# A change to a kernel

A Trainium2 kernel in raw Bass. Each change is traced through the code before it is run; then its result is given, and at the end why.

## The inputs

From the reference program:

~~~python
D_MODEL = 1024
BATCH = 1
SEQ = 512
DEPTH = 1
HEAD_DIM = 64
RWKV_WIDTH = D_MODEL // 2
RWKV_HEADS = RWKV_WIDTH // HEAD_DIM
DECAY_LORA = 64
ICLR_LORA = 64
RWKV_GN_EPS = 64e-5
NSA_WIDTH = D_MODEL // 4
NSA_HEADS = NSA_WIDTH // HEAD_DIM
N_BRANCH = 3
CMP_BLOCK = 32
CMP_STRIDE = 16
SEL_BLOCK = 64
SEL_TOPK = 16
WINDOW = 512
MEM_LEN = 256
MEM_WIDTH = D_MODEL // 4
MEM_HEADS = 4
MEM_HEAD_DIM = MEM_WIDTH // MEM_HEADS
MIX_WIDTH = RWKV_WIDTH + NSA_WIDTH + MEM_WIDTH
ROPE_THETA = 500000.0
ROPE_DIM = HEAD_DIM // 4
Q_BLOCK = 128
NORM_EPS = 1e-6
NEG_INF = -1e30
FORCE_SCORE = 1e4
RWKV_SIZES = (RWKV_WIDTH, RWKV_WIDTH, RWKV_WIDTH, RWKV_WIDTH, DECAY_LORA, ICLR_LORA)
NSA_SIZES = (NSA_WIDTH, NSA_WIDTH, NSA_HEADS * N_BRANCH) + (HEAD_DIM,) * 6
MEM_SIZES = (MEM_WIDTH, MEM_WIDTH)
RWKV_COLS = sum(RWKV_SIZES)
NSA_COLS = sum(NSA_SIZES)
MEM_COLS = sum(MEM_SIZES)
IN_COLS = RWKV_COLS + NSA_COLS + MEM_COLS
DEPTH_2 = 2
CHUNK = 64
QBLOCK = 128
EPS = 1e-6
SB_DH = 64
def setup_inputs(seed=0):
    out = dict(first_inputs(seed))
    for name, value in second_inputs(seed + 1).items():
        if name != "x":
            out[name + "_2"] = value
    return out
def setup_inputs(seed=0):
    import zlib
    import numpy as np
    out = dict(_drawn_inputs(seed))
    spreads = {}
    factors = {'rwkv_w_up': 8.0,
     'rwkv_k_k': 3.803,
     'rwkv_ln_w': 3.191,
     'rwkv_ln_b': 6.769,
     'nsa_gate_b': 4.463,
     'nsa_out_g': 2.962,
     'mem_out_g': 2.835,
     'ev_norm_2': 3.02,
     'diff_lq1_2': 8.0,
     'diff_subln_2': 5.265,
     'mla_g_cq_2': 8.0,
     'mla_g_ckv_2': 8.0,
     'od_norm_2': 6.231,
     'xa_norm_2': 8.0,
     'xa_mem_norm_2': 8.0,
     'final_norm_2': 2.845}
    for name, (base, spread) in spreads.items():
        noise = np.random.default_rng([zlib.crc32(name.encode()), seed]).standard_normal(out[name].shape)
        drawn = base * np.exp(spread * noise) if base else spread * noise
        out[name] = jnp.asarray(drawn.astype(out[name].dtype))
    for name, factor in factors.items():
        out[name] = (out[name] * factor).astype(out[name].dtype)
    return out
~~~

## The kernel

This version passes the check below. Parts that the changes do not touch are left out, as marked.

~~~python
from contextlib import ExitStack
from itertools import zip_longest
import concourse.bass as bass
from concourse import mybir
F32 = mybir.dt.float32
F32R = mybir.dt.float32r
ALU = mybir.AluOpType
ACT = mybir.ActivationFunctionType
AX = mybir.AxisListType.X
P = 128
T = 512
ND = 8
DECAY_C = 0.6065306597126334
NEG = -1e30
LAMBDA_INIT = 0.8 - 0.6
PCOLS = [
    ("norm_in_g", 8), ("mu", 17), ("w0", 4), ("a0h", 4), ("k_k", 4), ("k_a", 4), ("r_k", 4), ("ln_w", 4), ("ln_b", 4),
    ("nsa_out_g", 2), ("mem_norm_g", 8), ("mem_out_g", 2), ("norm_final_g", 8), ("pos", 32), ("ev_norm", 8),
    ("subln", 1), ("g_cq", 2), ("g_ckv", 1), ("od_norm", 8), ("xa_norm0", 8), ("xa_norm1", 8), ("xa_mem0", 8),
    ("xa_mem1", 8), ("mlp_norm0", 8), ("mlp_norm1", 8), ("final_norm", 8), ("lqk", 4), ("gate_b", 12), ("eps6", 1),
    ("gneps", 1), ("one", 1),
]
CCOLS = [("ident", 128), ("ones", 128), ("blk", 128), ("ntri", 128), ("nones", 128), ("causal", 128),
         ("rot_n", 128), ("rot_m", 128), ("sbm", 128)]
def offsets(cols):
    at, out = 0, {}
    for name, n in cols:
        out[name] = (at, n)
        at += n
    return out, at
POFF, PN = offsets(PCOLS)
COFF, CN = offsets(CCOLS)
class Counts:
    def __init__(self, sems, banks):
        self.sems, self.banks = sems, banks
        self.at, self.release = {}, {}
    def begin(self, counting):
        self.counting = counting
        self.n = dict.fromkeys(self.sems, 0)
        self.holder, self.prev, self.where = {}, {}, {}
        self.turn = 0
        self.units = [] if counting else self.units
        self.unit_n = {"pe": 0, "dve": 0, "act": 0}
        self.table = None
    def tell(self, eng, *key, frees=None):
        self.n[eng] += 1
        self.at[eng, key] = self.n[eng]
        if frees is not None:
            self.release[frees] = (eng, key)
        return self.sems[eng], 1
    def also(self, eng, *key):
        self.at[eng, key] = self.n[eng]
    def done(self, eng, *key):
        return self.sems[eng], 0 if self.counting else self.at[eng, key]
    def own(self, eng):
        return self.sems[eng], self.n[eng]
    def sent(self, name):
        self.n[name] += 16
        return self.sems[name], 16
    def landed(self, name, times):
        return self.sems[name], 16 * times
    def ring(self, *which):
        self.which, self.turn = which, 0
    def take(self, *key, bank=None):
        if bank is None:
            bank = self.which[self.turn % len(self.which)]
            self.turn += 1
        self.prev[key], self.holder[bank], self.where[key] = self.holder.get(bank), key, bank
        return self.banks[bank]
    def clear(self, *key):
        prev = self.prev[key]
        if prev is None or self.counting:
            return self.sems["pe"], 0
        return self.done(self.release[prev][0], *self.release[prev][1])
    def bank(self, *key):
        return self.banks[self.where[key]]
    def unit(self, name, u):
        n = self.unit_n["pe"]
        self.unit_n["pe"] += 1
        if self.counting:
            self.units.append((name, u))
        return n
    def next_unit(self, eng):
        n = self.unit_n[eng]
        self.unit_n[eng] += 1
        return n
class Counting:
    def __getattr__(self, name):
        return self.take
    def take(self, *args, **kwargs):
        return self
class Memory:
    pass
def weave(*lanes):
    lanes = list(lanes)
    while lanes:
        for lane in list(lanes):
            if next(lane, "end") == "end":
                lanes.remove(lane)
def chain(*streams):
    for s in streams:
        yield from s
def r3(ap, n):
    return ap.rearrange("p (j q) -> p j q", j=n)
def wide(ap, n):
    return ap.unsqueeze(1).to_broadcast([128, n, ap.shape[1]])
def mm(pe, out, lhsT, rhs, start, stop):
    return pe.matmul(out, lhsT, rhs, start=start, stop=stop, skip_group_check=True)
def tr(pe, M, out, in_):
    n = in_.shape[0]
    return pe.transpose(out, in_, M.C("ident")[0:n, 0:n])
def round_unit(K, M, a, u):
    a.wait_ge(*K.landed(f"raw{u % 4}", u // 4 + 1))
    if u >= 3:
        a.wait_ge(*K.done("pe", "unit", u - 3))
    a.activation(M.wr[u % 3][:, 0:1024], M.raw[u % 4], ACT.Copy).then_inc(*K.tell("act", "hi", u))
def rest_unit(K, M, v, u):
    w = M.wr[u % 3]
    v.wait_ge(*K.done("act", "hi", u))
    v.tensor_tensor(w[:, 1024:2048], M.raw[u % 4], w[:, 0:1024].bitcast(F32),
                    ALU.subtract).then_inc(*K.tell("dve", "lo", u))
def weight_hi(K, M, a):
    u = K.next_unit("act") + 1
    if u < len(K.units):
        round_unit(K, M, a, u)
def weight_lo(K, M, v):
    u = K.next_unit("dve") + 1
    if u < len(K.units):
        rest_unit(K, M, v, u)
def dense(K, M, pe, key, name, unit, hi, lo, nk=8, m=(0, 128), n=T, wk=0, fresh=None, same=None, last=True):
    u = K.unit(name, unit) if same is None else same
    w = M.wr[u % 3]
    b = K.take(*key)
    out = b[0:m[1] - m[0], 0:n]
    pe.wait_ge(*K.clear(*key))
    pe.wait_ge(*K.done("dve", "lo", u))
    for k in range(nk):
        w_hi = w[:, (wk + k) * 128 + m[0]:(wk + k) * 128 + m[1]]
        w_lo = w[:, 1024 + (wk + k) * 128 + m[0]:1024 + (wk + k) * 128 + m[1]]
        if fresh is not None:
            pe.wait_ge(*K.done("dve", *fresh, "lo", k))
        mm(pe, out, w_hi, hi[k], k == 0, False)
        mm(pe, out, w_hi, lo[k], False, False)
        done = mm(pe, out, w_lo, hi[k], False, k == nk - 1)
    done.then_inc(*K.tell("pe", *key))
    if last:
        K.also("pe", "unit", u)
    return u
def split_hi(K, M, a, name, i, src, hi, gcol, width=T):
    a.activation(hi, src, ACT.Copy, scale=gcol).then_inc(*K.tell("act", *name, "hi", i))
def split_lo(K, M, v, name, i, src, hi, lo, gcol):
    v.wait_ge(*K.done("act", *name, "hi", i))
    v.scalar_tensor_tensor(out=lo, in0=src, scalar=gcol, in1=hi.bitcast(F32), op0=ALU.mult,
                           op1=ALU.subtract).then_inc(*K.tell("dve", *name, "lo", i))
def square(K, a, name, i, src, acc, tmp, scale=1.0):
    if i >= 3:
        a.wait_ge(*K.done("dve", *name, "sum", i - 2))
    a.activation(tmp[i % 2] if i else acc, src, ACT.Square, scale=scale).then_inc(*K.tell("act", *name, "sq", i))
def add_square(K, v, name, i, acc, tmp):
    v.wait_ge(*K.done("act", *name, "sq", i))
    if i:
        v.wait_ge(*K.own("dve"))
        v.tensor_tensor(acc, acc, tmp[i % 2], ALU.add).then_inc(*K.tell("dve", *name, "sum", i))
def stats_tensor(K, M, pe, name, acc, n=T, last=7, ones="ones"):
    b = K.take(*name, "ss")
    pe.wait_ge(*K.clear(*name, "ss"))
    if last:
        pe.wait_ge(*K.done("dve", *name, "sum", last))
    else:
        pe.wait_ge(*K.done("act", *name, "sq", 0))
    mm(pe, b[:, 0:n], M.C(ones), acc, True, True).then_inc(*K.tell("pe", *name, "ss"))
def log_table(K, a):
    if K.table != "log":
        a.preload_act_table_set("natural_log_exp_and_others")
    K.table = "log"
def rsqrt(K, a, name, dst, src, scale, bias, frees):
    log_table(K, a)
    a.activation(dst, src, ACT.Ln, bias=bias, scale=scale).then_inc(*K.tell("act", *name, "ln", frees=frees))
    a.wait_ge(*K.own("act"))
    a.activation(dst, dst, ACT.Exp, scale=-0.5).then_inc(*K.tell("act", *name, "R"))
def stats_scalar(K, M, a, name, R, d, n=T):
    a.wait_ge(*K.done("pe", *name, "ss"))
    rsqrt(K, a, name, R, K.bank(*name, "ss")[:, 0:n], 1.0 / d, M.PV("eps6"), (*name, "ss"))
def tanh(K, a, out, in_, scale=1.0, bias=0.0):
    K.table = "exp"
    return a.activation(out, in_, ACT.Tanh, scale=scale, bias=bias)
def evac(K, M, v, key, dst, R, m=128):
    v.wait_ge(*K.done("pe", *key))
    v.wait_ge(*K.own("dve"))
    v.tensor_tensor(dst, K.bank(*key)[0:m, 0:dst.shape[1]], R, ALU.mult).then_inc(
        *K.tell("dve", *key, frees=key))
def turn_tensor(K, M, pe, key, src, m=128):
    b = K.take(*key, "t")
    pe.wait_ge(*K.clear(*key, "t"))
    pe.wait_ge(*K.done("dve", *key))
    for j in range(4):
        done = tr(pe, M, b[:, j * m:j * m + m], src[0:m, j * 128:j * 128 + 128])
    done.then_inc(*K.tell("pe", *key, "t"))
def turn_scalar(K, a, key, dst, m=128):
    a.wait_ge(*K.done("pe", *key, "t"))
    a.activation(dst, K.bank(*key, "t")[:, 0:4 * m], ACT.Copy).then_inc(
        *K.tell("act", *key, "t", frees=(*key, "t")))
class Item:
    def __init__(self, i, nk, prods, outs, gate=None):
        self.i, self.nk, self.prods, self.outs, self.gate = i, nk, prods, outs, gate
class Heads:
    def __init__(self, key, items, scale, ready, values, pr, pt, st, diag=None, first=True):
        self.key, self.items, self.scale, self.ready, self.values = key, items, scale, ready, values
        self.pr, self.pt, self.st, self.diag, self.first = pr, pt, st, diag, first
        self.heads = range(len(items[0].prods))
    def place(self, tiles, n, hh):
        nk = self.items[n].nk
        if len(self.heads) * nk <= T:
            return tiles[n % 2][0][:, hh * nk:hh * nk + nk]
        return tiles[n % 2][hh][:, 0:nk]
    def banks(self, n):
        return [self.heads] if len(self.heads) * self.items[n].nk <= T else [[hh] for hh in self.heads]
def head_tensor(K, M, pe, h):
    end = len(h.items)
    for step in range(end + 2):
        n = step
        if n < end:
            item = h.items[n]
            if n == 0:
                for w in h.ready:
                    pe.wait_ge(*K.done(*w))
            for hh in h.heads:
                K.take(*h.key, "s", n, hh)
                pe.wait_ge(*K.clear(*h.key, "s", n, hh))
            for hh in h.heads:
                for m, (l, r) in enumerate(item.prods[hh]):
                    done = mm(pe, K.bank(*h.key, "s", n, hh)[:, 0:item.nk], l, r, m == 0,
                              m == len(item.prods[hh]) - 1)
            done.then_inc(*K.tell("pe", *h.key, "s", n))
        n = step - 2
        if n >= 0:
            item = h.items[n]
            if n == 0:
# ... lines 239 to 322 left out
                    *K.tell("act", *h.key, "pt", n, frees=(*h.key, "t", n, g)))
        yield
def silu_scalar(K, a, key, src, tmp):
    a.wait_ge(*K.done("dve", *key))
    tanh(K, a, tmp, src, scale=0.5).then_inc(*K.tell("act", *key, "th"))
def silu_vector(K, v, key, src, tmp):
    v.wait_ge(*K.done("act", *key, "th"))
    v.tensor_scalar(tmp, tmp, 1.0, 0.5, ALU.add, ALU.mult).then_inc(*K.tell("dve", *key, "sg"))
    v.wait_ge(*K.own("dve"))
    v.tensor_tensor(src, tmp, src, ALU.mult).then_inc(*K.tell("dve", *key, "silu"))
def block_norm_tensor(K, M, pe, key, sq):
    b = K.take(*key, "bn")
    pe.wait_ge(*K.clear(*key, "bn"))
    pe.wait_ge(*K.done("act", *key, "bsq"))
    mm(pe, b, M.C("blk"), sq, True, True).then_inc(*K.tell("pe", *key, "bn"))
def block_norm_square(K, a, key, y, sq):
    a.activation(sq, y, ACT.Square).then_inc(*K.tell("act", *key, "bsq"))
def block_norm_scalar(K, M, a, key, sq):
    a.wait_ge(*K.done("pe", *key, "bn"))
    rsqrt(K, a, (*key, "bn"), sq, K.bank(*key, "bn"), 1.0 / 64, M.PV("eps6"), (*key, "bn"))
def block_norm_vector(K, v, key, y, gcol, sq, gate):
    v.wait_ge(*K.done("act", *key, "bn", "R"))
    v.scalar_tensor_tensor(out=y, in0=y, scalar=gcol, in1=sq, op0=ALU.mult, op1=ALU.mult).then_inc(
        *K.tell("dve", *key, "bnm"))
    v.wait_ge(*K.own("dve"))
    v.tensor_tensor(y, y, gate, ALU.mult).then_inc(*K.tell("dve", *key, "Y"))
def memory_split_scalar(K, M, a, name, mem, gname, hi, acc, tmp, which=range(ND)):
    for i in which:
        a.wait_ge(*K.landed(f"mem{i}", name[1] + 1))
        split_hi(K, M, a, name, i, mem[i], hi[i], M.PV(gname, i))
        square(K, a, name, i, mem[i], acc, tmp)
def memory_split_vector(K, M, v, name, mem, gname, hi, lo, acc, tmp, which=range(ND)):
    for i in which:
        split_lo(K, M, v, name, i, mem[i], hi[i], lo[i], M.PV(gname, i))
        add_square(K, v, name, i, acc, tmp)
def memory_tensor(K, M, pe, name, wname, n, hi, lo, acc, tmp):
    first = True
    for a in range(0, n, 2):
        for u in (a, a + 1):
            dense(K, M, pe, (*name, "k", u), wname, u, hi, lo, n=256, fresh=name if first else None)
            if first:
                stats_tensor(K, M, pe, name, acc, 256)
            first = False
            yield
        for u in (a, a + 1):
            dense(K, M, pe, (*name, "v", u), wname, n + u, hi, lo, n=256)
            yield
            b = K.take(*name, "vt", u)
            pe.wait_ge(*K.clear(*name, "vt", u))
            pe.wait_ge(*K.done("dve", *name, "v", u))
            for mt in range(2):
                done = tr(pe, M, b[:, mt * 128:mt * 128 + 128], tmp[u % 2][:, mt * 128:mt * 128 + 128])
            done.then_inc(*K.tell("pe", *name, "vt", u))
def memory_vector(K, M, v, name, n, kap, R, tmp):
    for a in range(0, n, 2):
        for u in (a, a + 1):
            weight_lo(K, M, v)
            if u == 0:
                v.wait_ge(*K.done("act", *name, "R"))
            evac(K, M, v, (*name, "k", u), kap(u), R)
            yield
        for u in (a, a + 1):
            weight_lo(K, M, v)
            if u >= 2:
                v.wait_ge(*K.done("pe", *name, "vt", u - 2))
            evac(K, M, v, (*name, "v", u), tmp[u % 2][:, 0:256], R)
            yield
def memory_scalar(K, M, a, name, n, vap, R):
    first = True
    for a0 in range(0, n, 2):
        for u in (a0, a0 + 1):
            weight_hi(K, M, a)
            if first:
                stats_scalar(K, M, a, name, R, 1024, 256)
            first = False
            yield
        for u in (a0, a0 + 1):
            weight_hi(K, M, a)
            yield
            b = K.bank(*name, "vt", u)
            a.wait_ge(*K.done("pe", *name, "vt", u))
            a.activation(vap(0, u), b[:, 0:128], ACT.Copy).then_inc(*K.tell("act", *name, "vt0", u))
            a.activation(vap(1, u), b[:, 128:256], ACT.Copy).then_inc(
                *K.tell("act", *name, "vt", u, frees=(*name, "vt", u)))
N0, M0 = ("n", 0), ("m", 0)
def start_tensor(K, M, pe):
    pe.wait_ge(*K.landed("cst", 2))
    b = K.take("lam")
    pe.wait_ge(*K.done("dve", "lqk"))
    mm(pe, b[:, 0:2], M.C("ones")[0:64, :], M.ls[0:64, 0:2], True, True).then_inc(*K.tell("pe", "lam"))
def start_vector(K, M, v):
    g = M.first
    v.wait_ge(*K.landed("cst", 2))
    for i in range(ND):
        split_lo(K, M, v, N0, i, M.X[i], M.hi[0][i], M.lo[0][i], M.PV("norm_in_g", i))
        if i == 1:
            rest_unit(K, M, v, 0)
        add_square(K, v, N0, i, g.x_acc, g.x_tmp)
        if i == 1:
            l4 = M.PV("lqk", 0, 4)
            v.tensor_tensor(M.ls[:, 0:2], l4[:, 0:2], l4[:, 2:4], ALU.mult).then_inc(*K.tell("dve", "lqk"))
    v.tensor_scalar(M.omm, M.PV("mu", 0, 17), -1.0, 1.0, ALU.mult, ALU.add).then_inc(*K.tell("dve", "omm"))
    v.tensor_scalar(M.w0h, M.PV("w0", 0, 4), 0.5, None, ALU.mult).then_inc(*K.tell("dve", "w0h"))
    v.tensor_scalar(M.a0h, M.PV("a0h", 0, 4), 0.5, None, ALU.mult).then_inc(*K.tell("dve", "a0h"))
    v.tensor_scalar(M.ls[:, 5:6], M.PV("subln"), 1.0 - LAMBDA_INIT, None, ALU.mult).then_inc(*K.tell("dve", "sub"))
    v.tensor_tensor(M.two, M.PV("norm_final_g", 0, 8), M.PV("ev_norm", 0, 8), ALU.mult).then_inc(*K.tell("dve", "two"))
def start_scalar(K, M, a):
    g = M.first
    a.wait_ge(*K.landed("cst", 2))
    for i in range(ND):
        a.wait_ge(*K.landed(f"x{i}", 1))
        split_hi(K, M, a, N0, i, M.X[i], M.hi[0][i], M.PV("norm_in_g", i))
        if i == 1:
            round_unit(K, M, a, 0)
        square(K, a, N0, i, M.X[i], g.x_acc, g.x_tmp)
def first_memory_tensor(K, M, pe):
    g = M.first
    yield
    yield
    yield from memory_tensor(K, M, pe, M0, "w_mem_kv", 2, g.mem_hi, g.mem_lo, g.mem_acc, g.mem_vtmp)
def first_memory_vector(K, M, v):
    g = M.first
    for part in (range(4), range(4, ND)):
        memory_split_vector(K, M, v, M0, g.mem, "mem_norm_g", g.mem_hi, g.mem_lo, g.mem_acc, g.mem_tmp, part)
        yield
    yield from memory_vector(K, M, v, M0, 2, g.kap, g.mem_R, g.mem_vtmp)
def first_memory_scalar(K, M, a):
    g = M.first
    for part in (range(4), range(4, ND)):
        memory_split_scalar(K, M, a, M0, g.mem, "mem_norm_g", g.mem_hi, g.mem_acc, g.mem_tmp, part)
        yield
    yield from memory_scalar(K, M, a, M0, 2, g.vap, g.mem_R)
def shifted_vector(K, M, v, key, mu, raw_t, dst):
    evac(K, M, v, key, raw_t, M.first.R)
    v.wait_ge(*K.own("dve"))
    v.tensor_scalar(dst, raw_t, M.omm[:, mu:mu + 1], None, ALU.mult).then_inc(*K.tell("dve", *key, "omm"))
    v.wait_ge(*K.own("dve"))
    v.scalar_tensor_tensor(out=dst[:, 1:T], in0=raw_t[:, 0:T - 1], scalar=M.PV("mu", mu), in1=dst[:, 1:T],
                           op0=ALU.mult, op1=ALU.add).then_inc(*K.tell("dve", *key, "mix"))
def lora_tensor(K, M, pe):
    g = M.first
    dense(K, M, pe, ("wd",), "w_in", 29, M.hi[0], M.lo[0], fresh=N0)
    stats_tensor(K, M, pe, N0, g.x_acc)
def lora_vector(K, M, v):
    g = M.first
    weight_lo(K, M, v)
    v.wait_ge(*K.done("act", *N0, "R"))
    shifted_vector(K, M, v, ("wd",), 16, g.rt, g.wdad)
    v.wait_ge(*K.done("act", "lam"))
    v.tensor_tensor(M.ls[:, 4:5], M.ls[:, 3:4], M.ls[:, 2:3], ALU.subtract).then_inc(*K.tell("dve", "lam0"))
    v.wait_ge(*K.own("dve"))
    v.tensor_scalar(M.ls[:, 4:5], M.ls[:, 4:5], LAMBDA_INIT, None, ALU.subtract).then_inc(*K.tell("dve", "lam"))
def lora_scalar(K, M, a):
    g = M.first
    weight_hi(K, M, a)
    stats_scalar(K, M, a, N0, g.R, 1024)
    a.wait_ge(*K.done("pe", "lam"))
    a.activation(M.ls[:, 2:4], K.bank("lam")[:, 0:2], ACT.Exp).then_inc(*K.tell("act", "lam", frees=("lam",)))
    a.wait_ge(*K.done("dve", "wd", "mix"))
    tanh(K, a, g.wdad[0:64, :], g.wdad[0:64, :]).then_inc(*K.tell("act", "wd"))
def half(x):
    return slice(x * 64, x * 64 + 64)
def masks_vector(K, M, v):
    v.wait_ge(*K.landed("rm", 3))
    for tile in M.lm2:
        masks = r3(tile, 4)
        v.tensor_copy(masks[64:128, :, 0:64], masks[64:128, :, 64:128]).then_inc(*K.tell("dve", "masks"))
    v.wait_ge(*K.own("dve"))
    for q in range(2):
        v.tensor_copy(M.first.eye[half(q), :], M.C("ident")[half(q), half(q)]).then_inc(*K.tell("dve", "eye"))
QUARTERS = [(c, h, q) for c in range(4) for h in range(2) for q in range(2)]
def inverse_tensor(K, M, pe, k, L):
    for c in range(4):
        for h in range(2):
            K.take(*k, "s4", c, h)
            pe.wait_ge(*K.clear(*k, "s4", c, h))
        if c == 0:
            pe.wait_ge(*K.done("dve", *k, "bh"))
        for z, src in enumerate((L.k, L.a)):
            for h in range(2):
                done = mm(pe, K.bank(*k, "s4", c, h)[:, z * 256:z * 256 + 256],
                          src[half(h), c * 128:c * 128 + 128], L.KR(c)[half(h), :], z == 0, True)
        done.then_inc(*K.tell("pe", *k, "s4", c))
        if c % 2:
            yield
    for h in range(2):
        K.take(*k, "ti", h)
        pe.wait_ge(*K.clear(*k, "ti", h))
    for c, h, q in QUARTERS:
        at = c * 128 + q * 64
        done = mm(pe, K.bank(*k, "ti", h)[half(q), c * 64:c * 64 + 64], L.KR(c, 0)[half(h), half(q)],
                  L.a[half(h), at:at + 64], c == 0, True)
    done.then_inc(*K.tell("pe", *k, "ti"))
    yield
    for l in range(1, 6):
        b = K.take(*k, "X", l)
        pe.wait_ge(*K.clear(*k, "X", l))
        pe.wait_ge(*K.done("dve", *k, "T", l - 1))
        for c in range(4):
            done = tr(pe, M, b[:, c * 128:c * 128 + 128], L.T[:, c * 128:c * 128 + 128])
        done.then_inc(*K.tell("pe", *k, "X", l))
        for q in range(2):
            K.take(*k, "z", l, q)
            pe.wait_ge(*K.clear(*k, "z", l, q))
        for c, h, q in QUARTERS:
            done = mm(pe, K.bank(*k, "z", l, q)[half(h), c * 64:c * 64 + 64],
                      L.S4[c][h][half(q), 256 + q * 64:320 + q * 64],
                      L.T[half(q), c * 128 + h * 64:c * 128 + h * 64 + 64], c == 0, True)
        done.then_inc(*K.tell("pe", *k, "z", l))
        yield
        for h in range(2):
            K.take(*k, "t", l, h)
            pe.wait_ge(*K.clear(*k, "t", l, h))
        pe.wait_ge(*K.done("act", *k, "X", l))
        pe.wait_ge(*K.done("dve", *k, "z", l))
        for c, h, q in QUARTERS:
            if l < 5 or q == 0:
                done = mm(pe, K.bank(*k, "t", l, h)[half(q), c * 64:c * 64 + 64],
                          L.Xt[half(h), c * 128 + q * 64:c * 128 + q * 64 + 64],
                          L.Z[half(h), q * 256 + c * 64:q * 256 + c * 64 + 64], c == 0, True)
        done.then_inc(*K.tell("pe", *k, "t", l))
        if l < 5:
            yield
    for h in range(2):
        K.take(*k, "th", h)
        pe.wait_ge(*K.clear(*k, "th", h))
    for c, h, q in QUARTERS:
        at = c * 128 + q * 64
        done = mm(pe, K.bank(*k, "th", h)[half(h), at:at + 64], L.Xt[half(h), at:at + 64],
                  L.Z[half(h), q * 256 + c * 64:q * 256 + c * 64 + 64], c == 0 and q == 0, True)
    done.then_inc(*K.tell("pe", *k, "th"))
# ... lines 554 to 906 left out
def rope_tensor(K, M, pe, key, rot, src, made):
    b = K.take(*key, "rot")
    pe.wait_ge(*K.clear(*key, "rot"))
    pe.wait_ge(*made)
    mm(pe, b, M.C(rot), src, True, True).then_inc(*K.tell("pe", *key, "rot"))
def rope_vector(K, v, key, src, dst, cos, sin, tmp, made=None):
    if made is not None:
        v.wait_ge(*made)
    v.wait_ge(*K.done("pe", *key, "rot"))
    v.wait_ge(*K.own("dve"))
    v.tensor_tensor(dst, src, cos, ALU.mult).then_inc(*K.tell("dve", *key, "cos"))
    v.tensor_tensor(tmp, K.bank(*key, "rot"), sin, ALU.mult).then_inc(
        *K.tell("dve", *key, "sin", frees=(*key, "rot")))
    v.wait_ge(*K.own("dve"))
    v.tensor_tensor(dst, dst, tmp, ALU.add).then_inc(*K.tell("dve", *key, "rope"))
# ... lines 922 to 937 left out
    before = None
# ... lines 939 to 947 left out
        before = (key,), "rot_n", src, K.done("dve", key)
# ... lines 949 to 987 left out
    before = None
# ... lines 989 to 999 left out
        before = (key,), src, dst
# ... lines 1001 to 1140 left out
def mem_heads(M, z):
    s = M.memh
    rows = [slice(0, 64), slice(64, 128)]
    items = [Item(i, 256, [[(s.q[hp, i * 128:i * 128 + 128], M.first.kap(z)[hp, :])] for hp in rows],
                  [[(("memo", z), hp.start, lambda j, hp=hp: M.first.vap(j, z)[:, hp])] for hp in rows])
             for i in range(4)]
    return Heads(("memh", z), items, 0.125, [("dve", "mq", z)], [("act", *M0, "vt", 1)], s.pr, s.pt, s.st)
# ... lines 1148 to 1188 left out
def both(x, y):
    for _ in zip_longest(x, y):
        yield
def first_layer(rwkv, nsa, heads, memory, mem, then=()):
    weave(chain(rwkv(0), rwkv(1)),
          chain(both(chain(nsa(), heads(0), heads(1)), chain(memory(), mem(0), mem(1))), then, both(rwkv(2), rwkv(3))))
def widen(K, *banks):
    K.ring(*banks)
    yield from ()
def split_scalar(K, M, a, name, layer, hi):
    for i in range(ND):
        a.wait_ge(*K.done("dve", "Y", layer, i) if (layer, i) in M.by_dve else K.done("act", "Y", layer, i))
        a.activation(hi[i], M.Y[i], ACT.Copy).then_inc(*K.tell("act", *name, "hi", i))
def split_vector(K, M, v, name, hi, lo):
    for i in range(ND):
        v.wait_ge(*K.done("act", *name, "hi", i))
        v.tensor_tensor(lo[i], M.Y[i], hi[i].bitcast(F32), ALU.subtract).then_inc(*K.tell("dve", *name, "lo", i))
class Next:
    def __init__(self, name, gname, hi, lo):
        self.name, self.gname, self.hi, self.lo = name, gname, hi, lo
def residual_tensor(K, M, pe, key, wname, u0, hi, lo, fresh=None):
    for u in range(ND):
        dense(K, M, pe, (*key, u), wname, u0 + u, hi, lo, fresh=fresh if u == 0 else None)
def residual_vector(K, M, v, key, nxt=None, squares=None):
    for u in range(ND):
        weight_lo(K, M, v)
        v.wait_ge(*K.done("pe", *key, u))
        v.tensor_tensor(M.X[u], M.X[u], K.bank(*key, u), ALU.add).then_inc(*K.tell("dve", *key, u, frees=(*key, u)))
        if nxt is not None:
            split_lo(K, M, v, nxt.name, u, M.X[u], nxt.hi[u], nxt.lo[u], M.PV(nxt.gname, u))
            add_square(K, v, nxt.name, u, M.acc, M.sq)
        if squares is not None:
            add_square(K, v, squares, u, M.acc, M.sq)
def residual_scalar(K, M, a, key, nxt=None, squares=None):
# ... lines 1223 to 1231 left out
FIN, EV = ("fin", 0), ("n", 1)
def between_tensor(K, M, pe):
    stats_tensor(K, M, pe, FIN, M.acc)
    stats_tensor(K, M, pe, EV, M.between.acc)
def between_vector(K, M, v):
    g = M.between
    for u in range(ND):
        weight_lo(K, M, v)
        v.wait_ge(*K.done("pe", "r0", u))
        v.tensor_tensor(M.X[u], M.X[u], K.bank("r0", u), ALU.add).then_inc(*K.tell("dve", "r0", u, frees=("r0", u)))
        split_lo(K, M, v, EV, u, M.X[u], M.hi[1][u], M.lo[1][u], M.two[:, u:u + 1])
        add_square(K, v, EV, u, g.acc, g.sq)
        add_square(K, v, FIN, u, M.acc, M.sq)
def factors_vector(K, M, v):
    g = M.between
    v.wait_ge(*K.done("act", *FIN, "R"))
    v.wait_ge(*K.done("pe", *EV, "ss"))
    v.tensor_tensor(g.t, K.bank(*EV, "ss"), g.R, ALU.mult).then_inc(*K.tell("dve", *EV, "t1", frees=(*EV, "ss")))
    v.wait_ge(*K.own("dve"))
    v.tensor_tensor(g.t, g.t, g.R, ALU.mult).then_inc(*K.tell("dve", *EV, "t2"))
    v.wait_ge(*K.done("act", *EV, "r"))
    v.tensor_tensor(M.R, g.t, g.R, ALU.mult).then_inc(*K.tell("dve", *EV, "R"))
def between_scalar(K, M, a):
    g = M.between
    for u in range(ND):
        weight_hi(K, M, a)
        a.wait_ge(*K.done("dve", "r0", u))
        split_hi(K, M, a, EV, u, M.X[u], M.hi[1][u], M.two[:, u:u + 1])
        square(K, a, EV, u, M.X[u], g.acc, g.sq, M.PV("norm_final_g", u))
        square(K, a, FIN, u, M.X[u], M.acc, M.sq)
def factors_scalar(K, M, a):
    g = M.between
    stats_scalar(K, M, a, FIN, g.R, 1024)
    a.wait_ge(*K.done("dve", *EV, "t2"))
    a.activation(g.t, g.t, ACT.Ln, bias=M.PV("eps6"), scale=1.0 / 1024).then_inc(*K.tell("act", *EV, "ln"))
    a.wait_ge(*K.own("act"))
    a.activation(g.t, g.t, ACT.Exp, scale=-0.5).then_inc(*K.tell("act", *EV, "r"))
def scale_vector(K, M, v, name, gname, i, R):
    v.scalar_tensor_tensor(out=M.X[i], in0=M.X[i], scalar=M.PV(gname, i), in1=R, op0=ALU.mult,
                           op1=ALU.mult).then_inc(*K.tell("dve", *name, "x", i))
def project(K, M, v, key, dst):
    weight_lo(K, M, v)
    if key == ("kr",):
        factors_vector(K, M, v)
    evac(K, M, v, key, dst, M.R)
# ... lines 1277 to 1400 left out
MQ, MK = ("mlq",), ("mlk",)
def low_tensor(K, M, pe, name, n):
    stats_tensor(K, M, pe, name, M.acc, last=n - 1)
# ... lines 1404 to 1413 left out
    stats_tensor(K, M, pe, MQ, M.acc, last=1)
# ... lines 1415 to 1417 left out
    stats_tensor(K, M, pe, MK, M.acc, last=0)
# ... lines 1419 to 1445 left out
def low_vector(K, M, v, name, n, gname, c, hi, lo):
    v.wait_ge(*K.done("act", *name, "R"))
    for i in range(n):
        v.scalar_tensor_tensor(out=c[i], in0=c[i], scalar=M.PV(gname, i), in1=M.even.R, op0=ALU.mult,
                               op1=ALU.mult).then_inc(*K.tell("dve", *name, "c", i))
    for i in range(n):
        v.wait_ge(*K.done("act", *name, "hi", i))
        v.tensor_tensor(lo[i], c[i], hi[i].bitcast(F32), ALU.subtract).then_inc(*K.tell("dve", *name, "lo", i))
# ... lines 1454 to 1484 left out
def low_scalar(K, M, a, name, n, d, c, hi):
    stats_scalar(K, M, a, name, M.even.R, d)
    for i in range(n):
        a.wait_ge(*K.done("dve", *name, "c", i))
        a.activation(hi[i], c[i], ACT.Copy).then_inc(*K.tell("act", *name, "hi", i))
# ... lines 1490 to 1541 left out
def mla_head_tensor(K, M, pe, h, L):
    K.take("mlo", h, bank=L.bank)
    yield from head_tensor(K, M, pe, mla_head(M, h, L))
def mla_head_vector(K, M, v, h, L):
    yield from head_vector(K, M, v, mla_head(M, h, L))
def mla_head_scalar(K, M, a, h, L):
    for n, _ in enumerate(head_scalar(K, M, a, mla_head(M, h, L))):
        if n == 5:
            a.wait_ge(*K.done("pe", "ml", h, "pv", 3))
            a.activation(M.Y[4 + h], K.bank("mlo", h), ACT.Copy).then_inc(*K.tell("act", "Y", 1, 4 + h, frees=("mlo", h)))
        yield
def even_layer(M, mla, head, diff):
    A, B, C = M.even.lanes
    weave(chain(mla(), head(0, A), head(1, A)), chain(diff(0, B), diff(2, B), head(2, B)),
          chain(diff(1, C), diff(3, C), head(3, C)))
def idle(n):
    for _ in range(n):
        yield
def cross_head(M, n, h, L):
    s = M.cross
    items = [Item(i, 256, [[(M.Y[2 * h + z][:, i * 128:i * 128 + 128], s.kap(2 * h + z)) for z in range(2)]],
                  [[(("xo", n, h, z), 0, lambda j, z=z: s.vap(j, 2 * h + z)) for z in range(2)]]) for i in range(4)]
    return Heads(("xh", n, h), items, 1.0 / 16, [("dve", "xq", n, h, 1), ("dve", "m", n + 1, "k", 2 * h + 1)],
                 [("act", "m", n + 1, "vt", 2 * h + 1)], [[x] for x in L.pr], [[x] for x in L.pt], L.st)
def queries_tensor(K, M, pe, n, h, r, fresh=None):
    for z in range(2):
        dense(K, M, pe, ("xq", n, h, z), f"wq{n}", 2 * h + z, M.hi[r], M.lo[r], fresh=fresh if z == 0 else None)
        if fresh is not None and z == 0:
            stats_tensor(K, M, pe, fresh, M.acc)
def queries_vector(K, M, v, n, h, fresh=None):
    for z in range(2):
        weight_lo(K, M, v)
        if fresh is not None and z == 0:
            v.wait_ge(*K.done("act", *fresh, "R"))
        evac(K, M, v, ("xq", n, h, z), M.Y[2 * h + z], M.R)
def queries_scalar(K, M, a, n, h, fresh=None):
    for z in range(2):
        weight_hi(K, M, a)
        if fresh is not None and z == 0:
            stats_scalar(K, M, a, fresh, M.R, 1024)
def cross_tensor(K, M, pe, n, h, L, r):
    if h >= 2:
        queries_tensor(K, M, pe, n, h, r)
        yield
    for z in range(2):
        K.take("xo", n, h, z, bank=L.banks[z])
    yield from head_tensor(K, M, pe, cross_head(M, n, h, L))
def cross_vector(K, M, v, n, h, L):
    if h >= 2:
        queries_vector(K, M, v, n, h)
        yield
    yield from head_vector(K, M, v, cross_head(M, n, h, L))
# ... lines 1594 to 1604 left out
def keys_tensor(K, M, pe, n, r):
    s = M.cross
    queries_tensor(K, M, pe, n, 0, r, ("n", 2 + 3 * n))
    yield
    queries_tensor(K, M, pe, n, 1, r)
    yield
    yield from memory_tensor(K, M, pe, ("m", n + 1), f"wkv{n}", 8, M.mem_hi[1 - r], M.mem_lo[1 - r], s.acc, s.vtmp)
def keys_vector(K, M, v, n, r):
    s = M.cross
    queries_vector(K, M, v, n, 0, ("n", 2 + 3 * n))
    yield
    memory_split_vector(K, M, v, ("m", n + 1), s.mem, f"xa_mem{n}", M.mem_hi[1 - r], M.mem_lo[1 - r], s.acc, s.sq)
    queries_vector(K, M, v, n, 1)
    yield
    yield from memory_vector(K, M, v, ("m", n + 1), 8, s.kap, s.R, s.vtmp)
def keys_scalar(K, M, a, n, r):
    s = M.cross
    queries_scalar(K, M, a, n, 0, ("n", 2 + 3 * n))
    yield
    memory_split_scalar(K, M, a, ("m", n + 1), s.mem, f"xa_mem{n}", M.mem_hi[1 - r], s.acc, s.sq)
    queries_scalar(K, M, a, n, 1)
    yield
    yield from memory_scalar(K, M, a, ("m", n + 1), 8, s.vap, s.R)
def cross_layer(M, keys, head):
    A, B = M.cross.lanes
    weave(keys(), chain(idle(7), head(0, A), head(2, A)), chain(idle(11), head(1, B), head(3, B)))
def mlp_tensor(K, M, pe, n, r):
    name = ("n", 3 + 3 * n)
    for q in range(4):
        for u in range(ND):
            dense(K, M, pe, ("up", n, q, u), f"w1{n}", q * 8 + u, M.hi[r], M.lo[r],
                  fresh=name if q == 0 and u == 0 else None)
            if q == 0 and u == 0:
                stats_tensor(K, M, pe, name, M.acc)
        residual_tensor(K, M, pe, ("dn", n, q), f"w2{n}", q * 8, M.hi[1 - r], M.lo[1 - r], ("h", n, q))
def mlp_vector(K, M, v, n, r, nxt, squares=None):
# ... lines 1641 to 1655 left out
def mlp_scalar(K, M, a, n, r, nxt, squares=None):
# ... lines 1657 to 1671 left out
OD = ("n", 4)
def sb_parts(L, hh, j):
    tile, o = {3: (L.w[hh], 384), 1: (L.w[hh], 0), 2: (L.w[2], hh * 256), 0: (L.w[3 + hh], 0)}[j]
    return tile[:, o:o + T - j * 128]
# ... lines 1676 to 1791 left out
                            pattern=[[1, 128]], channel_multiplier=-1).then_inc(*K.tell("pool", *k, "sp", j, hh))
        yield
        yield
    yield
def sb_layer(M, sb):
    A, B, C = M.sb.lanes
    weave(chain(sb(0, A), sb(3, A), sb(6, A)), chain(idle(4), sb(1, B), sb(4, B), sb(7, B)),
          chain(idle(8), sb(2, C), sb(5, C)))
def tensor_program(K, M, pe):
    K.ring(*range(6))
    lora_tensor(K, M, pe)
    start_tensor(K, M, pe)
    first_layer(lambda i: rwkv_tensor(K, M, pe, i, M.rwkv[i]), lambda: nsa_tensor(K, M, pe),
                lambda z: nsa_heads_tensor(K, M, pe, z), lambda: first_memory_tensor(K, M, pe),
                lambda z: mem_heads_tensor(K, M, pe, z),
                widen(K, *range(8)))
    K.ring(*range(8))
    residual_tensor(K, M, pe, ("r0",), "w_out", 0, M.hi[0], M.lo[0], ("y", 0))
    K.ring(*range(5))
    even_layer(M, lambda: mla_tensor(K, M, pe), lambda h, L: mla_head_tensor(K, M, pe, h, L),
               lambda h, L: diff_tensor(K, M, pe, h, L))
    K.ring(*range(8))
    residual_tensor(K, M, pe, ("r1",), "ev_w_out", 0, M.hi[1], M.lo[1], ("y", 1))
    for n, r in ((0, 0), (1, 0)):
        K.ring(*range(4))
        cross_layer(M, lambda: keys_tensor(K, M, pe, n, r), lambda h, L: cross_tensor(K, M, pe, n, h, L, r))
        K.ring(*range(8))
        residual_tensor(K, M, pe, ("rx", n), f"wo{n}", 0, M.hi[r], M.lo[r], ("y", 2 + 3 * n))
        mlp_tensor(K, M, pe, n, 1 - r)
        if n == 0:
            sb_layer(M, lambda z, L: sb_tensor(K, M, pe, z, L, 1))
            residual_tensor(K, M, pe, ("r4",), "sb_w_out", 0, M.hi[1], M.lo[1], ("y", 4))
    stats_tensor(K, M, pe, ("fin", 1), M.acc)
def vector_program(K, M, v):
    start_vector(K, M, v)
    lora_vector(K, M, v)
    first_layer(lambda i: rwkv_vector(K, M, v, i, M.rwkv[i]), lambda: nsa_vector(K, M, v),
                lambda z: nsa_heads_vector(K, M, v, z), lambda: first_memory_vector(K, M, v),
                lambda z: mem_heads_vector(K, M, v, z))
    split_vector(K, M, v, ("y", 0), M.hi[0], M.lo[0])
    for i in range(ND):
        v.wait_ge(*K.landed(f"x{i}", 2))
    between_vector(K, M, v)
    even_layer(M, lambda: mla_vector(K, M, v), lambda h, L: mla_head_vector(K, M, v, h, L),
               lambda h, L: diff_vector(K, M, v, h, L))
    split_vector(K, M, v, ("y", 1), M.hi[1], M.lo[1])
    residual_vector(K, M, v, ("r1",), Next(("n", 2), "xa_norm0", M.hi[0], M.lo[0]))
    for n in range(2):
        cross_layer(M, lambda: keys_vector(K, M, v, n, 0), lambda h, L: cross_vector(K, M, v, n, h, L))
        split_vector(K, M, v, ("y", 2 + 3 * n), M.hi[0], M.lo[0])
        residual_vector(K, M, v, ("rx", n), Next(("n", 3 + 3 * n), f"mlp_norm{n}", M.hi[1], M.lo[1]))
        if n == 0:
            mlp_vector(K, M, v, n, 1, Next(OD, "od_norm", M.hi[1], M.lo[1]))
            sb_layer(M, lambda z, L: sb_vector(K, M, v, z, L))
            split_vector(K, M, v, ("y", 4), M.hi[1], M.lo[1])
            residual_vector(K, M, v, ("r4",), Next(("n", 5), "xa_norm1", M.hi[0], M.lo[0]))
        else:
            mlp_vector(K, M, v, n, 1, None, ("fin", 1))
    v.wait_ge(*K.done("act", "fin", 1, "R"))
    for i in range(ND):
        scale_vector(K, M, v, ("fin", 1), "final_norm", i, M.R)
def scalar_program(K, M, a):
    start_scalar(K, M, a)
    lora_scalar(K, M, a)
    first_layer(lambda i: rwkv_scalar(K, M, a, i, M.rwkv[i]), lambda: nsa_scalar(K, M, a),
                lambda z: nsa_heads_scalar(K, M, a, z), lambda: first_memory_scalar(K, M, a),
                lambda z: mem_heads_scalar(K, M, a, z))
    split_scalar(K, M, a, ("y", 0), 0, M.hi[0])
    between_scalar(K, M, a)
    even_layer(M, lambda: mla_scalar(K, M, a), lambda h, L: mla_head_scalar(K, M, a, h, L),
               lambda h, L: diff_scalar(K, M, a, h, L))
    split_scalar(K, M, a, ("y", 1), 1, M.hi[1])
    residual_scalar(K, M, a, ("r1",), Next(("n", 2), "xa_norm0", M.hi[0], M.lo[0]))
    for n in range(2):
        cross_layer(M, lambda: keys_scalar(K, M, a, n, 0), lambda h, L: cross_scalar(K, M, a, n, h, L))
        split_scalar(K, M, a, ("y", 2 + 3 * n), 2 + 3 * n, M.hi[0])
        residual_scalar(K, M, a, ("rx", n), Next(("n", 3 + 3 * n), f"mlp_norm{n}", M.hi[1], M.lo[1]))
        if n == 0:
            mlp_scalar(K, M, a, n, 1, Next(OD, "od_norm", M.hi[1], M.lo[1]))
            sb_layer(M, lambda z, L: sb_scalar(K, M, a, z, L))
            split_scalar(K, M, a, ("y", 4), 4, M.hi[1])
            residual_scalar(K, M, a, ("r4",), Next(("n", 5), "xa_norm1", M.hi[0], M.lo[0]))
        else:
            mlp_scalar(K, M, a, n, 1, None, ("fin", 1))
    stats_scalar(K, M, a, ("fin", 1), M.R, 1024)
def pool_program(K, M, g):
    sb_layer(M, lambda z, L: sb_pool(K, g, z, L))
def load(K, s, name, dst, src):
    s.dma_start(dst, src).then_inc(*K.sent(name))
def sync_program(K, M, s, dram):
    load(K, s, "cst", M.pv, dram["pvec"])
    for n, (name, u) in enumerate(K.units):
        if n >= 4:
            s.wait_ge(*K.done("dve", "lo", n - 4))
        if n == 0:
            load(K, s, "x0", M.X[0], dram["xT"][0])
        load(K, s, f"raw{n % 4}", M.raw[n % 4], dram[name][u])
        if n == 0:
            load(K, s, "cst", M.cst, dram["cst"])
            for i in range(1, ND):
                load(K, s, f"x{i}", M.X[i], dram["xT"][i])
        if n == 2:
            load(K, s, "lora", M.first.lora, dram["lora"])
            for j in range(4):
                load(K, s, "w1", M.nsa.w1[j], dram["cmp_w1"][:, j * T:j * T + T])
            load(K, s, "w1", M.nsa.w2[0:64, 0:192], dram["cmp_w2"])
        if n == 3:
            for i in range(ND):
                load(K, s, f"mem{i}", M.first.mem[i], dram["memT"][i])
            load(K, s, "ncs", M.nsa.cos, dram["nsa_cos"])
            load(K, s, "ncs", M.nsa.sin, dram["nsa_sin"])
        if n == 5:
            for dst, src in ((M.first.m512, dram["m512"]), (M.lm2[0], dram["lm"][0]), (M.lm2[1], dram["lm"][1])):
                load(K, s, "rm", dst, src)
            load(K, s, "cmask", M.nsa.cm[:, 0:256], dram["cmp_mask"])
        if (name, u) == ("w_out", 0):
            s.wait_ge(*K.done("pe", "rw", 1, "var"))
            for i in range(ND):
                load(K, s, f"x{i}", M.X[i], dram["xT"][i])
        if (name, u) == ("w_out", 5):
            s.wait_ge(*K.done("dve", "r0", 0))
            for j in range(3):
                w = min(T, 1280 - j * T)
                load(K, s, "cs", M.even.dist_t[j][:, 0:w], dram["dist"][:, j * T:j * T + w])
            load(K, s, "cs", M.even.cm, dram["cmask"])
            load(K, s, "mcs", M.even.cos, dram["mla_cos"])
            load(K, s, "mcs", M.even.sin, dram["mla_sin"])
        if (name, u) in (("ev_w_out", 4), ("sb_w_out", 4)):
            s.wait_ge(*K.done("dve", "r1" if name == "ev_w_out" else "r4", 0))
            for i in range(ND):
                load(K, s, f"mem{i}", M.cross.mem[i], dram["mem2T"][i])
    for i in range(ND):
        s.wait_ge(*K.done("dve", "fin", 1, "x", i))
        load(K, s, "out", dram["outT"][i], M.X[i])
    s.wait_ge(*K.landed("out", ND))
LOADS = ["cst", "cs", "ncs", "mcs", "cmask", "w1", "rm", "lora", "out"] + [f"{k}{i}" for k in ("x", "mem") for i in range(8)] + [
    f"raw{i}" for i in range(4)]
TILES = 46
def build(nc, dram):
    with ExitStack() as ctx:
        def sb(name, cols, dt=F32):
            return ctx.enter_context(nc.sbuf_tensor(name, [P, cols], dt))[:, :]
        M = Memory()
        M.cst, M.pv, omm, st = sb("cst", CN), sb("pv", PN), sb("omm", 40), [sb(f"st{i}", 66) for i in range(16)]
        M.raw = [sb(f"raw{i}", 1024) for i in range(4)]
        M.wr = [sb(f"wr{i}", 2048, F32R) for i in range(3)]
        at = fence_address(nc.sbuf_base)
        sb("tiles", (TILES + 32) * T + 16)
        def tile(name, n, dt=F32):
            return nc.alloc_sbuf_tensor_at(name, [P, T], dt, offset=at + n * T * 4)[:, :]
        def tiles(name, n, count=1):
            return [tile(f"{name}{i}", n + i) for i in range(count)]
        def plain(r, n):
            return TILES + r * 16 + n
        def halves(ts):
            return [t[:, h * 256:h * 256 + 256] for t in ts for h in range(2)]
        M.C = lambda name: M.cst[:, COFF[name][0]:COFF[name][0] + COFF[name][1]]
        M.PV = lambda name, i=0, n=1: M.pv[:, POFF[name][0] + i:POFF[name][0] + i + n]
        M.omm, M.w0h, M.a0h, M.ls = omm[:, 0:17], omm[:, 17:21], omm[:, 21:25], omm[:, 25:31]
        M.two = omm[:, 31:39]
        M.X, M.Y = tiles("X", 0, 8), tiles("Y", 8, 8)
        M.hi = [[tile(f"hi{r}_{i}", plain(r, i), F32R) for i in range(ND)] for r in range(2)]
        M.lo = [[tile(f"lo{r}_{i}", plain(r, 8 + i), F32R) for i in range(ND)] for r in range(2)]
        M.mem_hi, M.mem_lo = [halves(x[0:4]) for x in M.hi], [halves(x[0:4]) for x in M.lo]
        M.R, M.acc, M.sq = tile("R", 16), tile("acc", 17), tiles("sq", 18, 2)
        M.by_dve = [(0, i) for i in range(8)] + [(1, i) for i in range(4)] + [(4, i) for i in range(8)]
        g = M.first = Memory()
        g.R, g.m512, M.lm2, g.lora, g.wdad = M.R, tile("m512", 17), tiles("lm", 18, 2), tile("lora", 20), tile("wdad", 21)
        g.lm = lambda l: M.lm2[l // 4][:, l % 4 * 128:l % 4 * 128 + 64]
        g.eye = M.lm2[0][:, 64:128]
        g.mem = halves([tile(f"mem0_{n}", n) for n in (28, 29, 30, 34)])
        g.mem_hi, g.mem_lo = (halves([tile(f"mem{n}{i}", at_ + i, F32R) for i in range(4)]) for n, at_ in (
            ("hi", 8), ("lo", 12)))
        stats, g.mem_tmp = halves([tile("mem_stats", plain(1, 10))]), halves([tile("mem_sq", plain(1, 11))])
        g.mem_acc, g.mem_R = stats
        g.mem_vtmp = tiles("mem_v", plain(1, 12), 2)
        g.x_acc, g.x_tmp, g.rt = tile("x_acc", 27), tiles("x_sq", 31, 2), tile("wd_raw", 33)
        kts, vts = tile("mem_kt", 44), tile("mem_vt", 45)
        g.kap = lambda u: kts[:, u * 256:u * 256 + 256]
        g.vap = lambda mt, u: vts[:, mt * 256 + u * 128:mt * 256 + u * 128 + 128]
        def pair_tiles(name, n, g_at, xf, s4, y, stats, after=None):
            L = Memory()
            L.S4 = [[tile(f"{name}S4_{c}{h}", s4[c * 2 + h]) for h in range(2)] for c in range(4)]
            roles = ("k", "a", "sg", "S", "Sx", "kk", "v", "kr0", "kr1", "tmp", "r", "rt")
            L.k, L.a, L.sg, L.S, L.Sx, L.kk, L.v, L.kr0, L.kr1, L.tmp, L.r, L.rt = (
                tile(name + role, n[j]) for j, role in enumerate(roles))
            L.Xt, L.M, L.vt, L.kt, L.bt, L.T, L.Z, L.tmp2 = (
                tile(name + role, n[j]) for j, role in ((0, "X"), (2, "M"), (3, "vt"), (4, "kt"), (5, "bt"), (9, "T"),
                                                        (11, "Z"), (0, "tmp2")))
            L.g, L.TH = tile(name + "g", g_at), M.Y[y]
            L.XF = nc.alloc_sbuf_tensor_at(name + "XF", [P, 2 * T], F32, offset=at + xf * T * 4)[:, :]
            L.KR = lambda c, which=None: (L.kr0, L.kr1)[c // 2][:, c % 2 * 256 + (which or 0) * 128:c % 2 * 256 + (
                256 if which is None else which * 128 + 128)]
            L.st, L.after = stats, after
            return L
        A = [pair_tiles(f"ra{i}_", [*range(22, 32), 33, 35], 32, 33, range(0, 8), i, st[0]) for i in range(2)]
        late = ("rw", 3, "pg")
        B = pair_tiles("rb_", [plain(1, 8 + i) for i in range(8)] + [36, 37, 42, 38], 39, 20,
                       [plain(0, i) for i in range(8)], 2, st[1], late)
        C = pair_tiles("rc_", [plain(1, i) for i in range(8)] + [40, 41, 43, 44], 45, 42,
                       [plain(0, 8 + i) for i in range(8)], 3, st[12], late)
        M.rwkv, M.before = [*A, B, C], [None, 0, None, None]
        s = M.nsa = Memory()
        s.cos, s.sin, s.w1, s.w2, s.cm = (tile("nsa_cos", 36), tile("nsa_sin", 37), tiles("cmp_w1", 38, 4),
                                          tile("cmp_w2", 42), tile("cmp_mask", 43))
        s.q, s.qr = tiles("nsa_q", plain(1, 0), 2), tiles("nsa_qr", plain(1, 2), 2)
        s.kcv, s.ks, s.kw, s.vsw, s.cp = (tile("nsa_" + n, plain(1, 4 + i)) for i, n in enumerate(
            ("kcv", "ks", "kw", "vsw", "cp")))
        s.tmp, s.tmp2 = tile("nsa_tmp", plain(1, 14)), tile("nsa_tmp2", plain(1, 15))
        s.kexp = nc.alloc_sbuf_tensor_at("nsa_kexp", [P, 2 * T], F32, offset=at + plain(1, 2) * T * 4)[:, :]
        s.sq, s.pr = s.tmp2, [tiles("nsa_pra", 38, 2), tiles("nsa_prb", 40, 2)]
        s.pt = [tiles("nsa_pta", 42, 2), [tile("nsa_ptb0", plain(1, 0)), tile("nsa_ptb1", plain(1, 1))]]
        s.h, s.kc, s.vc, s.gl, s.sc, s.st = st[2:4], st[4], st[5], st[6], st[7], st[8:10]
        s = M.memh = Memory()
        s.q, s.st = tile("mem_q", plain(1, 9)), st[10:12]
        s.pr, s.pt = [[x] for x in tiles("mem_pr", plain(1, 10), 2)], [[x] for x in tiles("mem_pt", plain(1, 12), 2)]
        s = M.between = Memory()
        s.R, s.t, s.acc, s.sq = tile("r", 31), tile("rt", 30), tile("facc", 32), tiles("fsq", 33, 2)
        s = M.even = Memory()
        d = s.dist_t = tiles("dist", 20, 3)
        s.dist = lambda i: (d[0][:, 0:128], d[2][:, 0:256], d[0][:, 128:512], d[1])[i]
        s.cm = tile("cmask", 23)[:, 0:128]
        s.cos, s.sin, s.kr, s.kn, s.vn = (tile("mla_cos", 24), tile("mla_sin", 25), tile("mla_kr", 26),
                                          tiles("mla_kn", 27, 4), tiles("mla_vn", 31, 4))
        s.qrp, s.pr, s.R = tiles("mla_qr", 35, 2), tiles("mla_pr", 37, 2), s.kn[3]
        A, B, C = s.lanes = Memory(), Memory(), Memory()
        A.pr, A.pt, A.st, A.bank = s.pr, [s.cos, s.sin], st[0:2], 5
        for L, name, at_, bank in ((B, "db_", list(range(39, 46)) + [plain(0, 3)], 6),
                                   (C, "dc_", [plain(0, i) for i in (4, 5, 6, 7, 11, 12, 13, 14)], 7)):
            L.q, L.k, L.v, L.pr2 = (tile(name + n, at_[i]) for i, n in enumerate(("q", "k", "v", "p2")))
            L.pr, L.pt = [[tile(f"{name}{n}{i}", at_[j + i]) for i in range(2)] for n, j in (("pr", 4), ("pt", 6))]
# ... lines 2023 to 2034 left out
        M.mlp_tmp = tiles("mlp", 20, 4)
# ... lines 2036 to 2041 left out
        banks = [ctx.enter_context(nc.psum_tensor(f"ps{i}", [P, 512], F32))[:, :] for i in range(8)]
        sems = {n: ctx.enter_context(nc.semaphore("s_" + n)) for n in ["pe", "dve", "act", "pool"] + LOADS}
        K = Counts(sems, banks)
# ... lines 2045 to 2052 left out
def fence_address(start):
    return (start + 31) // 32 * 32
# ... lines 2055 to 2063 left out
    def rot(half):
        m = np.zeros((128, 128))
        for h in range(2):
            for x in range(half):
                m[h * 64 + half + x, h * 64 + x] = -1.0
                m[h * 64 + x, h * 64 + half + x] = 1.0
        return m
    c["rot_n"], c["rot_m"] = rot(8), rot(32)
    out = {"cst": np.concatenate([c[n].astype(f) for n, _ in CCOLS], axis=1)}
    def tables(half, base):
        inv = f(base) ** (-np.arange(half, dtype=f) / f(half))
        ang = np.arange(T, dtype=f)[None, :] * inv.astype(f)[:, None]
        cos, sin = np.ones((128, T), f), np.zeros((128, T), f)
        for h in range(2):
            for z in range(2):
                r = h * 64 + z * half
                cos[r:r + half], sin[r:r + half] = np.cos(ang), np.sin(ang)
        return cos, sin
# ... lines 2082 to 2099 left out
def _units(w, cols=None):
    import numpy as np
    if cols is not None:
        w = np.concatenate([w[:, c0:c1] for c0, c1 in cols], axis=1)
    k, m = w.shape
    return np.ascontiguousarray(w.reshape(k // 128, 128, m // 128, 128).transpose(2, 1, 0, 3)).reshape(
        m // 128, 128, k)
def _layout(x):
# ... lines 2108 to 2122 left out
    out["w_mem_kv"] = _units(x["w_mem_kv"][0])
    out["w_out"] = _units(x["w_out"][0])
    e = x["ev_w_in_2"][0]
    out["ev_w_in"] = _units(e, [(0, 1984), (1920, 1984)])
# ... lines 2127 to 2141 left out
    def w1(a):
        return a.reshape(32, 64, 64).transpose(1, 0, 2).reshape(64, 2048)
# ... lines 2144 to 2146 left out
    def cols(a):
        return np.asarray(a).reshape(-1, 128).T
    z64 = np.zeros(64, f)
    pos = x["nsa_cmp_pos"][0].T
    p = {
# ... lines 2152 to 2161 left out
        "gate_b": np.tile(x["nsa_gate_b"][0][None, :], (128, 1)),
# ... lines 2163 to 2169 left out
def kernel(**inputs):
# ... lines 2171 to 2176 left out
    for name, a in arrays.items():
        dram[name] = nc.dram_tensor("d_" + name, a.shape, mybir.dt.from_np(a.dtype), kind="ExternalInput").ap()
    dram["outT"] = nc.dram_tensor("d_outT", (8, 128, T), F32, kind="ExternalOutput").ap()
# ... lines 2180 to 2184 left out
~~~

## The check

Each version is built for the chip and then run in the instruction-level simulator with its race detector on. The run must end, and the outputs must be finite and agree with the reference within bounds. A version can fail by a data race, a semaphore race, a deadlock, NaN or inf, wrong values, a read of memory that it has not written, or a refusal by the build. The simulator fills memory that was never written with NaN and refuses most reads of bytes that still belong to an earlier tile.

## Change 1, to the kernel above

~~~diff
--- before.py
+++ after.py
@@ -120,7 +120,7 @@
     v.tensor_tensor(w[:, 1024:2048], M.raw[u % 4], w[:, 0:1024].bitcast(F32),
                     ALU.subtract).then_inc(*K.tell("dve", "lo", u))
 def weight_hi(K, M, a):
-    u = K.next_unit("act") + 1
+    u = K.next_unit("act") + 2
     if u < len(K.units):
         round_unit(K, M, a, u)
 def weight_lo(K, M, v):
@@ -435,6 +435,7 @@
         if i == 1:
             round_unit(K, M, a, 0)
         square(K, a, N0, i, M.X[i], g.x_acc, g.x_tmp)
+    round_unit(K, M, a, 1)
 def first_memory_tensor(K, M, pe):
     g = M.first
     yield
~~~

### Trace

1. The diff, hunk by hunk.
 - Hunk 1: `weight_hi` now computes `u = K.next_unit("act") + 2`. The ScalarE rounding of unit u into `M.wr[u % 3][:, 0:1024]` moves one call earlier. It touches `raw{u%4}`, `wr[u%3]`, the ScalarE count "hi" and the waits on `raw`, `pe` "unit".
 - Hunk 2: `start_scalar` ends with `round_unit(K, M, a, 1)`, after the eight splits and squares. Unit 0 is still rounded at i == 1.

2. Is each unit rounded exactly once? Start: units 0 and 1. The first `weight_hi` (in `lora_scalar`) has n = 0 and rounds unit 2; call n rounds n + 2. With N units, call N-3 rounds N-1 and calls N-2, N-1 fall outside `u < len(K.units)`. All units are covered once. During counting, `K.units` fills as the tensor program runs; if the scalar program is counted before that, the guard would be off, but the old form shared this guard. The driver is in left-out lines of build; it must already give consistent counts with +1.

3. Slot reuse of `wr`. Rounding u waits `K.done("pe", "unit", u - 3)`. Call n rounds n + 2, waiting for the matmuls of unit n - 1. Before, call n rounded n + 1 and waited for n - 2. Unit u writes the high half of `wr[u%3]`; its earlier readers are the unit u-3 matmuls, closed by that wait, and `rest_unit` u-3, which reads the high half on VectorE. The PE waits `done("dve","lo",u-3)` before its matmuls, so their completion covers that read. `rest_unit` u writes the low half after "hi" u, hence also after pe unit u-3. Memory order closes.

4. Raw buffers. Sync loads unit n into `raw[n%4]` after `done("dve","lo", n-4)`. Lo n-4 waits for hi n-4, so both readers are done. Rounding n+2 needs raw n+2, which needs lo n-2. VectorE makes lo n-2 in its call n-3. No new race, only an earlier need.

5. Now the cycle question: does ScalarE at call n, waiting for PE unit n-1, block something PE needs to finish unit n-1? Unit n-1 needs lo n-1, produced at VectorE call n-2, its `hi`/`lo` operands, and a bank cleared by `K.clear`. The ScalarE work that unit n-1 or an earlier PE instruction needs must precede call n on ScalarE. Work after call n-1 precedes call n. In `memory_scalar`, call for k0 is followed by `stats_scalar`, then call k1. PE: k0, stats, k1; k1's call waits k0. Fine.

6. First trips. Call 0 rounds 2: u < 3, no PE wait; raw2 needs no lo. Call 1 rounds 3: waits PE unit 0, needing lo 0 from `start_vector` and fresh splits, all before. Raw3 has no wait. Call 2 rounds 4: raw0 needs lo 0. In `start_scalar`, `round_unit(1)` waits raw1, loaded on Sync after x1..x7 without a wait. Good. VectorE makes lo 1 in `lora_vector`. Good.

7. `residual`: `between_scalar` call u comes before `done("dve","r0",u)`. Call u waits for PE unit of r0 u-1. Its operands: `split_scalar` hi precedes, lo on VectorE. The bank clear among eight banks needs DVE evacuations r0 u-9 or earlier holders. VectorE at r0 u-2 waits for ScalarE splits of u-2, which precede call u-1. Fine. The sync load at ("w_out",0) waits `done("pe","rw",1,"var")`, at ("w_out",5) `done("dve","r0",0)`, and memory loads at ("ev_w_out",4) wait r1 0.

8. Do those gated loads arrive in time? Unit w_out 5 raw is issued before its gate within the same iteration; w_out 6 comes after `dve r0 0`. ScalarE rounds w_out 6 at call of w_out 4, after doing r0 0..3: satisfied. For w_out 0, raw is loaded first; w_out 1 waits behind `pe rw 1 var`. It is rounded at the call of the unit two before w_out 1, which is the last unit before w_out 0, somewhere in the first layer, with rw 2, 3 possibly projecting after rw 1. `first_layer` puts rwkv(1) in the first chain and 2 and 3 later; the last units belong to rwkv 2/3 or `nsa`. The order there is decided by left-out rwkv lines, but `late = ("rw", 3, "pg")` guards the B and C reuse of `M.hi[0]`/`M.lo[0]` tiles, so those projections come before the pair inverses of 2 and 3.

9. What would close it? `pe rw 1 var` must not depend on ScalarE work issued after the last projection's `weight_hi`. Previously w_out 1 was rounded at call w_out 0, in `between_scalar`, after the whole first layer and `split_scalar`. Now it is rounded inside `first_layer`, while lane one may still be in rwkv(1), whose inverse uses `done("act", *k, "X", l)` in every round. If so: ScalarE waits `raw` of w_out 1; Sync waits `rw 1 var`; PE waits a later ScalarE result. A closed cycle. Whether lane two's nsa and heads last until rwkv(1) ends is not printed.

10. The other gates: ev_w_out 5 and sb_w_out 5 sit behind `r1 0` and `r4 0`, and are rounded at call 3, after residual 0 on ScalarE. These close. The n == 2, 3, 5 loads carry no additional waits.

11. Weighing: buffers and counts stay ordered, so a race is not expected. The exposed place is the Sync gate at ("w_out", 0), now met by a ScalarE wait placed inside the woven first layer. With projections of pairs 2 and 3 early in their stream and rwkv(1)'s normalisation at its end, a hang is the likelier outcome, though unseen lane lengths could avert it.

Verdict before the run: it deadlocks (chance of passing: 36 in 100).

### Result

The version deadlocked.

~~~text
DeadlockException: Deadlock detected!
simulate(): machine quiescent with 35 timeline(s) still parked — deadlock:
  core 0 I-12978: parked on SemWait { wait: SyncWait { sync_type: semaphore, id: 102, ant_name: Some("s_act"), wait_mode: sem_ge_imm, wait_value: Some(260), wait_reg: None }, receive_overhead_ns: 7 }
  core 0 I-16590: parked on SemWait { wait: SyncWait { sync_type: semaphore, id: 132, ant_name: Some("s_raw3"), wait_mode: sem_ge_imm, wait_value: Some(144), wait_reg: None }, receive_overhead_ns: 4 }
  core 0 I-19233: parked on SemWait { wait: SyncWait { sync_type: semaphore, id: 101, ant_name: Some("s_dve"), wait_mode: sem_ge_imm, wait_value: Some(1419), wait_reg: None }, receive_overhead_ns: 35 }
[cut]
~~~

## Trying a fix

Steps 9 and 11 found it. `s_raw3 >= 144` is ScalarE's `landed("raw3", 9)`, hence unit 35, likely `w_out` 1 (30 `w_in` plus 4 `w_mem_kv` units precede `w_out` 0). Its load must precede the `rw 1 var` gate; moving that gate one unit later keeps `X` protected.

~~~diff
--- before.py
+++ after.py
@@ -1906,5 +1906,5 @@
                 load(K, s, "rm", dst, src)
             load(K, s, "cmask", M.nsa.cm[:, 0:256], dram["cmp_mask"])
-        if (name, u) == ("w_out", 0):
+        if (name, u) == ("w_out", 1):
             s.wait_ge(*K.done("pe", "rw", 1, "var"))
             for i in range(ND):
~~~

Raw unit 35 is now issued before the gate and needs only `lo` 31. Unit 36, behind the gate, is rounded in `between_scalar`, after the first layer. The `X` reloads keep their wait and still precede `between_vector`. The later gates wait on residual 0, finished well before the early rounding. The risk is a second cycle in left-out lanes, where ScalarE now waits for PE unit n - 1 before work that unit needs. Chance of passing: 77 in 100.

The patched version passed the check.

The run confirms that moving the gate behind raw load 35 cures the deadlock; the patched version was not run on a chip. The early rounding stays whole. The `X` reloads now also queue behind Sync's wait for `lo` 31 and the load of unit 35. The split into 30 and 4 units rests on left-out lines, as "likely" says. No printed line shows another gate to move.

## Why change 1 failed

A wait may move earlier only if what it waits for depends on nothing that its own engine does later. Here the gate in `sync_program` tied a raw load to the end of rwkv(1). Before the change, program order protected it: ScalarE had queued all its first-layer work by then. A chip would hang too: the waits are semaphores in in-order programs, and the Trainium skill's page on debugging hangs lists unsatisfiable semaphore waits as a cause.

The trace in hindsight. The verdict was right. Steps 8, 9 and 11 decided it. Step 9 left open "Whether lane two's nsa and heads last until rwkv(1) ends"; the result settles only that call 33 comes, on the ScalarE queue, before work that `pe rw 1 var` needs; which lane holds that call is not printed. Step 8's use of `late` to place the projections was a guess on left-out rwkv lines. Step 8's clearing of the `w_out` 5 gate and step 10's of the `ev_w_out` and `sb_w_out` gates agree with the patched version, which passed with them unchanged. No second fault showed.

To carry over. When a prefetch moves one unit earlier, check every load queue for a gate placed between units, and ask whether the engine that now waits earlier must still do work on which that gate depends.
